# A change to a kernel

A Trainium2 kernel in Tile. Each change is traced through the code before it is run; then its result is given, and at the end why.

## The inputs

From the reference program:

~~~python
D_MODEL = 1024
BATCH = 1
SEQ = 1024
DEPTH = 1
MIX_WIDTH = D_MODEL
CONV_WIDTH = MIX_WIDTH // 2
FFT_WIDTH = MIX_WIDTH - CONV_WIDTH
GROUP_DIM = 64
CONV_HEADS = CONV_WIDTH // GROUP_DIM
FFT_GROUPS = FFT_WIDTH // GROUP_DIM
IN_PROJ_WIDTH = 3 * CONV_WIDTH + FFT_WIDTH
CONV_K = 3
MEM_LEN = 256
XATTN_HEADS = 4
XATTN_HEAD_DIM = D_MODEL // XATTN_HEADS
N_EXPERTS = 32
TOP_K = 4
D_EXPERT = D_MODEL
SWIGLU_LIMIT = 7.0
SWIGLU_ALPHA = 1.702
ROW_BLOCK = 128
EPS = 1e-5
kernel_name = "hymba_conv_fnet_xmem_moe_encoder"
_drawn_inputs = setup_inputs
def setup_inputs(seed: int = 0) -> dict:
    key = jax.random.key(seed)
    ks = jax.random.split(key, 24)
    f32 = jnp.float32
    def nrm(k, shape, scale):
        return jax.random.normal(k, shape, f32) * scale
    def gain(k, shape):
        return 1.0 + 0.02 * jax.random.normal(k, shape, f32)
    L = DEPTH
    return {
        "x": nrm(ks[0], (BATCH, SEQ, D_MODEL), 1.0),
        "mem": nrm(ks[1], (BATCH, MEM_LEN, D_MODEL), 1.0),
        "norm_mix": gain(ks[2], (L, D_MODEL)),
        "w_in": nrm(ks[3], (L, D_MODEL, IN_PROJ_WIDTH), D_MODEL ** -0.5),
        "conv_w": nrm(ks[4], (L, CONV_K, CONV_WIDTH), CONV_K ** -0.5),
        "g_conv_out": gain(ks[5], (L, CONV_WIDTH)),
        "g_fft_out": gain(ks[6], (L, FFT_WIDTH)),
        "w_out": nrm(ks[7], (L, MIX_WIDTH, D_MODEL), MIX_WIDTH ** -0.5),
        "norm_xattn": gain(ks[8], (L, D_MODEL)),
        "norm_mem": gain(ks[9], (L, D_MODEL)),
        "w_q": nrm(ks[10], (L, D_MODEL, D_MODEL), D_MODEL ** -0.5),
        "w_k": nrm(ks[11], (L, D_MODEL, D_MODEL), D_MODEL ** -0.5),
        "w_v": nrm(ks[12], (L, D_MODEL, D_MODEL), D_MODEL ** -0.5),
        "w_o": nrm(ks[13], (L, D_MODEL, D_MODEL), D_MODEL ** -0.5),
        "norm_ffn": gain(ks[14], (L, D_MODEL)),
        "w_router": nrm(ks[15], (L, D_MODEL, N_EXPERTS), D_MODEL ** -0.5),
        "b_router": nrm(ks[16], (L, N_EXPERTS), 0.01),
        "w_gate_up": nrm(ks[17], (L, N_EXPERTS, D_MODEL, 2 * D_EXPERT), D_MODEL ** -0.5),
        "b_gate_up": nrm(ks[18], (L, N_EXPERTS, 2 * D_EXPERT), 0.02),
        "w_down": nrm(ks[19], (L, N_EXPERTS, D_EXPERT, D_MODEL), D_EXPERT ** -0.5),
        "b_down": nrm(ks[20], (L, N_EXPERTS, D_MODEL), 0.02),
        "norm_final": gain(ks[21], (D_MODEL,)),
    }
def setup_inputs(seed=0):
    import zlib
    import numpy as np
    out = dict(_drawn_inputs(seed))
    spreads = {}
    factors = {'norm_xattn': 6.783,
     'norm_mem': 4.567,
     'b_gate_up': 20.724,
     'b_down': 23.789,
     'norm_final': 7.56,
     'norm_ffn': 5.135,
     'b_router': 6.892}
    for name, (base, spread) in spreads.items():
        noise = np.random.default_rng([zlib.crc32(name.encode()), seed]).standard_normal(out[name].shape)
        drawn = base * np.exp(spread * noise) if base else spread * noise
        out[name] = __import__('jax').numpy.asarray(drawn.astype(out[name].dtype))
    for name, factor in factors.items():
        out[name] = (out[name] * factor).astype(out[name].dtype)
    return out
~~~

## The kernel

This version passes the check below. Parts that the changes do not touch are left out, as marked.

~~~python
from contextlib import ExitStack
import numpy as np
import concourse.bass as bass
import concourse.tile as tile
from concourse import mybir
from concourse.bass import ds
from concourse._compat import with_exitstack
F32 = mybir.dt.float32
F32R = mybir.dt.float32r
BF16 = mybir.dt.bfloat16
I32 = mybir.dt.int32
U32 = mybir.dt.uint32
AF = mybir.ActivationFunctionType
ALU = mybir.AluOpType
AX = mybir.AxisListType
P = 128
S = 1024
D = 1024
KT = D // P
H2 = 512
HF = 256
NE = 32
ESTR = S + P
EPS = 1e-5
LIMIT = 7.0
ALPHA = 1.702
N64 = 2
N32 = 18
STATIC = NE - 1
EARLY = 6
NBLK = 64
RAWS = 9
HELD = 6
AHEAD = 4
V_GMIX, V_GXA, V_GMEM, V_GFFN, V_GC, V_GF, V_CW = 0, 8, 16, 24, 32, 36, 40
C_ID, C_TRI, C_COS, C_SIN, C_ALT = 0, 128, 256, 384, 512
def rem_rows(r):
    if r < N64 or r == STATIC:
        return 64
    return 32 if r < N32 else 0
def rank_order():
    heavy, light = list(range(N32)), list(range(N32, STATIC))
    n, nl = len(heavy) + len(light), len(light)
    order = [STATIC]
    for i in range(n):
        order.append(light.pop(0) if (i + 1) * nl // n > i * nl // n else heavy.pop(0))
    return order
@with_exitstack
def kernel_body(ctx: ExitStack, tc: tile.TileContext, A, out, dbg=None):
    nc = tc.nc
    PS = bass.MemoryType.PSUM
    cp = ctx.enter_context(tc.tile_pool(name="cp", bufs=1))
    dp = ctx.enter_context(tc.tile_pool(name="dp", bufs=1, space=bass.MemoryType.DRAM))
    mp = ctx.enter_context(tc.tile_pool(name="mp", bufs=1))
    mmp = ctx.enter_context(tc.tile_pool(name="mmp", bufs=4, space=PS))
    tpp = ctx.enter_context(tc.tile_pool(name="tpp", bufs=2, space=PS))
    smp = ctx.enter_context(tc.tile_pool(name="smp", bufs=2, space=PS))
    ordered = ExitStack()
    ordered.enter_context(tc.manual_schedule())
    def mm_bank(name="mm"):
        return mmp.tile([P, H2], F32, name=name, tag="mm")
    def tp_bank(name="tp"):
        return tpp.tile([P, H2], F32, name=name, tag="tp")
    def sm_bank(name="sm"):
        return smp.tile([P, H2], F32, name=name, tag="sm")
    def s8(name, shape, dt=F32):
        return mp.tile(list(shape), dt, name=name, tag="s8", bufs=20)
    def s4(name, shape, dt=F32):
        return mp.tile(list(shape), dt, name=name, tag="s4", bufs=7)
    def t2(name, shape=(P, H2), dt=F32):
        return mp.tile(list(shape), dt, name=name, tag="t2", bufs=6)
    def small(name, shape, dt=F32, bufs=1):
        return mp.tile(list(shape), dt, name=name, bufs=bufs)
    def dump(name, ap):
        if dbg and name in dbg:
            nc.gpsimd.dma_start(out=dbg[name], in_=ap)
    def f(ap):
        return ap.bitcast(F32)
    def rsqrt(dst, v, tmp):
        nc.vector.tensor_scalar(tmp.bitcast(I32), v.bitcast(I32), 1, None, op0=ALU.logical_shift_right)
        nc.vector.tensor_scalar(dst.bitcast(I32), tmp.bitcast(I32), -1.0, float(0x5F3759DF), op0=ALU.mult, op1=ALU.add)
        for _ in range(3):
            nc.vector.scalar_tensor_tensor(tmp, dst, v, dst, op0=ALU.mult, op1=ALU.mult)
            nc.vector.tensor_scalar(tmp, tmp, -0.5, 1.5, op0=ALU.mult, op1=ALU.add)
            nc.vector.tensor_tensor(dst, dst, tmp, op=ALU.mult)
    def split(src, dh, dl, scale=None):
        if scale is None:
            nc.scalar.activation(dh, src, AF.Copy)
            nc.vector.tensor_tensor(dl, src, f(dh), op=ALU.subtract)
        else:
            nc.scalar.activation(dh, src, AF.Copy, scale=scale)
            nc.vector.scalar_tensor_tensor(dl, src, scale, f(dh), op0=ALU.mult, op1=ALU.subtract)
    fill = []
    def mm3(ps, pairs, start=True, stop=True):
        n = len(pairs)
        for i, ((lh, ll), (rh, rl)) in enumerate(pairs):
            nc.tensor.matmul(ps, lh, rh, start=start and i == 0, stop=False)
            nc.tensor.matmul(ps, lh, rl, start=False, stop=False)
            nc.tensor.matmul(ps, ll, rh, start=False, stop=stop and i == n - 1)
            if fill:
                fill.pop(0)()
    def sum_cols(srcs):
        b = sm_bank("colps")
        k = 0
        for src in srcs:
            for j in range(src.shape[-1] // P):
                def one(k=k, s=src[:, j * P:(j + 1) * P]):
                    nc.tensor.matmul(b[:, k:k + 1], s, ones[:, 0:1], start=True, stop=True)
                fill.append(one)
                k += 1
        return b[:, :k]
# ... lines 112 to 124 left out
    def rms_diag(c):
        k = c.shape[-1]
        dg = t2("dg")
        nc.vector.tensor_tensor(dg[:, :k * P].rearrange("p (k t) -> p k t", k=k), ident[:, None, :].to_broadcast([P, k, P]),
                                c[:, :, None].to_broadcast([P, k, P]), op=ALU.mult)
        return dg[:, :k * P]
    def rms_row(dg, dst):
        ps = sm_bank("rowps")[:, :dg.shape[-1]]
        nc.tensor.matmul(ps, ones, dg, start=True, stop=True)
        nc.scalar.activation(dst, ps, AF.Copy)
    def sq_acc(src, acc, first, eng=nc.vector):
        n = src.shape[-1]
        if first:
            nc.scalar.activation(acc, src, AF.Square)
        else:
            q = t2("sq")
            nc.scalar.activation(q[:, :n], src, AF.Square)
            eng.tensor_tensor(acc, acc, q[:, :n], op=ALU.add)
    acc_d = dp.tile([S + P, D], F32, name="acc_d")
    h_d = dp.tile([S + P, D], F32, name="h_d")
    x1_d = dp.tile([2, KT, P, H2], F32, name="x1_d")
    tab_d = dp.tile([NE * ESTR, 2], I32, name="tab_d")
    ov_d = dp.tile([NBLK, 2], I32, name="ov_d")
    hs = [slice(h * H2, (h + 1) * H2) for h in range(2)]
# ... lines 149 to 156 left out
    def load_w(n, pieces=1, between=None):
        while len(raws) < min(n, len(specs)):
            src, kt = specs[len(raws)]
            raw = s4("wraw", [P, kt, S // kt])
            m = kt // pieces
            for q in range(pieces):
                nc.sync.dma_start(out=raw[:, q * m:(q + 1) * m], in_=src[:, q * m:(q + 1) * m])
                if between:
                    between(q)
            raws.append(raw)
    def split_part(raw, t, q, m):
        split(raw[:, q * m:(q + 1) * m], t[0][:, q * m:(q + 1) * m], t[1][:, q * m:(q + 1) * m])
    def new_part(i):
        kt = raws[i].shape[1]
        parts.append((s4("wh", [P, kt, S // kt], F32R), s4("wl", [P, kt, S // kt], F32R)))
        return parts[-1]
    def split_w(n):
        while len(parts) < min(n, len(specs)):
            i = len(parts)
            split_part(raws[i], new_part(i), 0, raws[i].shape[1])
    def next_w(ahead=1):
        i = used[0]
        used[0] += 1
        load_w(i + 2 + ahead)
        split_w(i + 1 + ahead)
        return parts[i]
    vec = cp.tile([P, 52], F32, name="vec")
    nc.scalar.dma_start(out=vec, in_=A["vec"])
    cst = cp.tile([P, 2 * P], F32, name="cst")
    ident = cst[:, C_ID:C_ID + P]
    ones = cp.tile([P, P], F32, name="ones")
    nc.vector.memset(ones, 1.0)
    nc.scalar.activation(ones[:, 0:1], ones[:, 0:1], AF.Copy)
    brt = cp.tile([P, NE], F32, name="brt")
    iot = cp.tile([P, NE], F32, name="iot")
    iote = cp.tile([P, NE], F32, name="iote")
    ioti = cp.tile([P, NE], I32, name="ioti")
    tri = cp.tile([P, P], BF16, name="tri")
    oneb = cp.tile([P, P], BF16, name="oneb")
    msum = cp.tile([P, NE], F32, name="msum")
    msb = cp.tile([P, NE], BF16, name="msb")
    tokid = cp.tile([P, 8], I32, name="tokid")
    eid = cp.tile([64, 8], F32, name="eid")
    jd = cp.tile([P, 2], F32, name="jd")
    def consts():
        nc.scalar.dma_start(out=brt, in_=A["b_router"].partition_broadcast(P))
        nc.scalar.dma_start(out=eid, in_=A["eid"])
        nc.scalar.dma_start(out=jd, in_=A["jd"])
        nc.gpsimd.iota(ioti, pattern=[[1, NE]], base=0, channel_multiplier=0)
        nc.gpsimd.iota(tokid, pattern=[[P, 8]], base=P, channel_multiplier=1)
        nc.vector.tensor_copy(iot, ioti)
        nc.vector.tensor_scalar(iote, iot, float(ESTR), None, op0=ALU.mult)
        nc.vector.tensor_copy(tri, cst[:, C_TRI:C_TRI + P])
        nc.vector.memset(oneb, 1.0)
        nc.vector.memset(msum, 0.0)
        nc.vector.memset(msb, 0.0)
# ... lines 213 to 216 left out
    def xk(h, k):
        return xh[h][k // 4][:, k % 4, :], xl[h][k // 4][:, k % 4, :]
    def load_x(h, g):
        for q in range(4):
            nc.sync.dma_start(out=xraw[h][g][:, q, :], in_=A["xT"][h, g * 4 + q])
    def split_x(h, kk):
        g, k = kk // 4, kk % 4
        split(xraw[h][g][:, k, :], xh[h][g][:, k, :], xl[h][g][:, k, :], scale=vec[:, V_GMIX + kk:V_GMIX + kk + 1])
    def sum_x(h, kk, sx):
        sq_acc(xraw[h][kk // 4][:, kk % 4, :], sx, kk == 0)
    def z_mm(w, h, bank=mm_bank):
        ps = bank()
        mm3(ps, [((w[0][:, k, :], w[1][:, k, :]), xk(h, k)) for k in range(KT)])
        return ps
    uT = [s8(f"uT{h}", [P, 4, H2]) for h in range(2)]
    def u_out(ps, ct, h):
        nc.vector.tensor_tensor(uT[h][:, ct, :], ps, row1[:, h, :], op=ALU.mult)
# ... lines 234 to 247 left out
    pu = [z_mm(w0, 0)]
# ... lines 249 to 278 left out
    AB = []
# ... lines 280 to 309 left out
    def fold_pe(ct):
        if not AB:
            AB.extend([[s8(f"ab{i}{q}", [P, 4, H2], F32R) for q in range(2)] for i in range(2)])
        th, tl = folds[ct][:, :4, :], folds[ct][:, 4:, :]
        for i in range(2):
            ps = mm_bank()
            for j in range(4):
                s = slice((j % 2) * P, (j % 2 + 1) * P)
                mm3(ps[:, j * P:(j + 1) * P], [((th[:, 2 * i + j // 2, s], tl[:, 2 * i + j // 2, s]),
                                                (chd[:, i, 0, :], chd[:, i, 1, :]))])
            split(ps, AB[i][0][:, ct, :], AB[i][1][:, ct, :])
# ... lines 321 to 354 left out
    def nothing():
        pass
    def fold_first():
        for i in range(2):
            split(cs[i], chd[:, i, 0, :], chd[:, i, 1, :])
        fold_dve(0)
    def fold_next(ct):
        def go():
            fold_pe(ct)
            if ct < 3:
                fold_dve(ct + 1)
        return go
    dtab = []
    def dft_tables():
        dtab.extend([s8("dth", [P, 8, HF], F32R), s8("dtl", [P, 8, HF], F32R)])
        for i in range(4):
            raw = t2("dtr")
            nc.sync.dma_start(out=raw, in_=A["dft"][:, i * H2:(i + 1) * H2])
            rv = raw.rearrange("p (a b) -> p a b", a=2)
            split(rv, dtab[0][:, 2 * i:2 * i + 2, :], dtab[1][:, 2 * i:2 * i + 2, :])
# ... lines 375 to 378 left out
    def mem_k(k):
        return mraw[0][:, k, :] if k < 4 else mraw[k // 2 - 1][:, k % 2, :]
    def load_mem():
        mraw.append(s4("memr", [P, 4, HF]))
        nc.sync.dma_start(out=mraw[0], in_=A["memT"][:, 0:4, :])
        for g in range(2):
            mraw.append(t2("memr2", [P, 2, HF]))
            nc.sync.dma_start(out=mraw[1 + g], in_=A["memT"][:, 4 + 2 * g:6 + 2 * g, :])
    mem = {}
    def mem_squares():
        mq = mem["q"] = t2("mq", [P, 2, HF])
        for k in range(KT):
            nc.scalar.activation(mq[:, min(k, 1), :], mem_k(k), AF.Square)
            if k:
                nc.vector.tensor_tensor(mq[:, 0, :], mq[:, 0, :], mq[:, 1, :], op=ALU.add)
    def mem_rms():
        mem["r"] = rms_diag(rms_cols(sum_cols([mem["q"][:, 0, :]]), D))
    def mem_norm():
        mq = mem["q"]
        rms_row(mem["r"], mq[:, 1, :])
        for k in range(KT):
            nc.vector.scalar_tensor_tensor(mem_k(k), mem_k(k), vec[:, V_GMEM + k:V_GMEM + k + 1], mq[:, 1, :],
                                           op0=ALU.mult, op1=ALU.mult)
# ... lines 402 to 405 left out
    def seq_mm(ct):
        sb = []
        for i in range(2):
            ps = mm_bank()
            for j in range(2):
                mm3(ps[:, j * HF:(j + 1) * HF],
                    [((AB[i][0][:, ct, (2 * j + nt) * P:(2 * j + nt + 1) * P], AB[i][1][:, ct, (2 * j + nt) * P:(2 * j + nt + 1) * P]),
                      (dtab[0][:, (2 * i + j) * 2 + nt, :], dtab[1][:, (2 * i + j) * 2 + nt, :])) for nt in range(2)])
            sb.append(ps)
        return sb
# ... lines 416 to 447 left out
    def mem_mm():
        wh, wl = next_w()
        ps = tp_bank()
        mm3(ps[:, :HF], [((wh[:, k, :], wl[:, k, :]), (mh[:, k, :], ml[:, k, :])) for k in range(KT)])
        return ps
    def mem_out(j, ps):
        if j < KT:
            split(ps[:, :HF], kth[:, j, :], ktl[:, j, :])
        else:
            nc.scalar.activation(vT[:, j - KT, :], ps[:, :HF], AF.Copy)
    sq = {0: sq0[0], 1: sq0[1]}
    ps = {}
# ... lines 460 to 462 left out
        ps[j] = mem_mm()
# ... lines 464 to 501 left out
    def logit_scale():
        rs = rms_cols(sum_cols(row4), D, 256.0)
        nrs = small("nrs", [P, 8])
        nc.vector.tensor_scalar(nrs, rs, -1.0, None, op0=ALU.mult)
        sc.extend([rs, nrs])
    pT, late = [], []
    def flush():
        while late:
            late.pop(0)()
# ... lines 511 to 513 left out
        for hh in range(2):
# ... lines 515 to 527 left out
        st = small("st", [P, 8], bufs=4)
# ... lines 529 to 550 left out
            def back(pr=pr, h=h, tsl=tsl):
                if pt[h] is None:
                    pt[h] = (s8(f"pth{hp}{h}", [P, 4, H2], F32R), s8(f"ptl{hp}{h}", [P, 4, H2], F32R))
                tb = tp_bank()
                for j in range(4):
                    nc.tensor.transpose(tb[:, j * P:(j + 1) * P], pr[:, j * P:(j + 1) * P], ident)
                split(tb.rearrange("p (a b) -> p a b", a=4), pt[h][0][:, :, tsl], pt[h][1][:, :, tsl])
# ... lines 558 to 560 left out
    def split_v(t):
        if t == 5:
            vt.extend([s8("vth", [P, KT, HF], F32R), s8("vtl", [P, KT, HF], F32R)])
        if t >= 5 and t < 7:
            s = slice((t - 5) * 4, (t - 4) * 4)
            split(vT[:, s, :], vt[0][:, s, :], vt[1][:, s, :])
    M = scores_matrix(0)
    logit_scale()
    scores(0, M, lambda t: None)
    M = scores_matrix(1)
    scores(1, M, split_v)
    VW = []
# ... lines 573 to 594 left out
    gff = s4("gff", [P, D])
# ... lines 596 to 603 left out
    tiles = [dict() for _ in range(8)]
    BT = []
    def tile_a(t, x2, c0):
        T = tiles[t]
        tsl = slice(t * P - c0, t * P - c0 + P)
        T["xt"] = s4("xt", [P, D])
        T["ht"] = s4("ht", [P, D])
        T["lp"] = sm_bank("lgps")
        for q in range(2):
            tb = tp_bank()
            for j in range(4):
                nc.tensor.transpose(tb[:, j * P:(j + 1) * P], x2(q * 4 + j)[:, tsl], ident)
            nc.scalar.activation(T["xt"][:, q * H2:(q + 1) * H2], tb, AF.Copy)
        for k in range(KT):
            nc.tensor.matmul(T["lp"][:, :NE], x2(k)[:, tsl], wr[:, k, :], start=k == 0, stop=k == KT - 1)
        T["r3"] = small("r3", [P, 4], bufs=2)
        nc.scalar.activation(T["ht"], T["xt"], AF.Square, accum_out=T["r3"][:, 0:1])
    def tile_b(t):
        T = tiles[t]
        r3 = T["r3"]
        nc.vector.tensor_scalar(r3[:, 0:1], r3[:, 0:1], 1.0 / D, EPS, op0=ALU.mult, op1=ALU.add)
        rsqrt(r3[:, 1:2], r3[:, 0:1], r3[:, 2:3])
        lg = small("lg", [P, NE], bufs=2)
        nc.vector.scalar_tensor_tensor(lg, T["lp"][:, :NE], r3[:, 1:2], brt, op0=ALU.mult, op1=ALU.add)
        nc.gpsimd.tensor_scalar(T["ht"], T["xt"], r3[:, 1:2], None, op0=ALU.mult)
        nc.gpsimd.tensor_tensor(T["ht"], T["ht"], gff, op=ALU.mult)
        nc.scalar.dma_start(out=h_d[(t + 1) * P:(t + 2) * P, :], in_=T["ht"])
        w = T["w"] = small("rt", [P, 32], bufs=2)
        ix = small("rix", [P, 8], U32, bufs=2)
        nc.vector.max(out=w[:, 0:8], in_=lg)
        nc.vector.max_index(out=ix, in_max=w[:, 0:8], in_values=lg)
        nc.vector.tensor_scalar(w[:, 8:9], w[:, 0:1], -1.0, None, op0=ALU.mult)
        nc.scalar.activation(w[:, 9:13], w[:, 0:4], AF.Exp, bias=w[:, 8:9], accum_out=w[:, 13:14])
        nc.vector.tensor_copy(w[:, 16:20], ix[:, 0:4])
        oh = T["oh"] = mp.tile([P, 4, NE], F32, name="oh", tag="oh", bufs=3)
        nc.vector.tensor_tensor(oh, iot[:, None, :].to_broadcast([P, 4, NE]),
                                w[:, 16:20, None].to_broadcast([P, 4, NE]), op=ALU.is_equal)
        mk = T["mk"] = small("mk", [P, NE], bufs=2)
        nc.vector.tensor_reduce(mk, oh.rearrange("p k e -> p e k"), axis=AX.X, op=ALU.add)
        T["mkb"] = small("mkb", [P, NE], BF16, bufs=2)
        nc.vector.tensor_copy(T["mkb"], mk)
        nc.vector.reciprocal(w[:, 14:15], w[:, 13:14])
        nc.vector.tensor_scalar(w[:, 24:28], w[:, 9:13], w[:, 14:15], None, op0=ALU.mult)
        ow = mp.tile([P, 4, NE], F32, name="ow", tag="oh", bufs=3)
        nc.vector.tensor_tensor(ow, oh, w[:, 24:28, None].to_broadcast([P, 4, NE]), op=ALU.mult)
        T["wd"] = small("wd", [P, NE], bufs=2)
        nc.vector.tensor_reduce(T["wd"], ow.rearrange("p k e -> p e k"), axis=AX.X, op=ALU.add)
    def tile_c(t):
        T = tiles[t]
        ps = T["ps"] = sm_bank("posps")
        nc.tensor.matmul(ps[:, :NE], tri, T["mkb"], start=True, stop=False)
        nc.tensor.matmul(ps[:, :NE], oneb, msb, start=False, stop=True)
        nc.tensor.transpose(ps[:NE, HF:HF + P], T["wd"], ident)
        T["wdT"] = t2("wdT", [NE, P])
        nc.scalar.activation(T["wdT"], ps[:NE, HF:HF + P], AF.Copy)
    def tile_d(t):
        T = tiles[t]
        w, oh = T["w"], T["oh"]
        nc.vector.tensor_tensor(msum, msum, T["mk"], op=ALU.add)
        nc.vector.tensor_copy(msb, msum)
        sb = small("sb", [P, NE], bufs=2)
        nc.vector.tensor_tensor(sb, T["ps"][:, :NE], iote, op=ALU.add)
        nc.vector.tensor_tensor(oh, oh, sb[:, None, :].to_broadcast([P, 4, NE]), op=ALU.mult)
        nc.vector.tensor_reduce(w[:, 20:24], oh, axis=AX.X, op=ALU.add)
        sl = small("slot", [P, 4], I32, bufs=4)
        nc.vector.tensor_copy(sl, w[:, 20:24])
        pl = small("pl", [P, 4, 2], I32, bufs=4)
        nc.vector.tensor_copy(pl[:, :, 0], tokid[:, t:t + 1].to_broadcast([P, 4]))
        nc.vector.tensor_copy(f(pl[:, :, 1]), w[:, 24:28])
        spacer = small("spacer", [1, 4])
        for k in range(4):
            i = nc.gpsimd.indirect_dma_start(out=tab_d[:, :], out_offset=bass.IndirectOffsetOnAxis(ap=sl[:, k:k + 1], axis=0),
                                             in_=pl[:, k, :], in_offset=None)
            for o in scat:
                tc.declare_no_dep(i.ins, o.ins, reason="slots are distinct")
            scat.append(i)
            nc.gpsimd.memset(spacer, 0.0)
    def tile_e(t):
        T = tiles[t]
        for c in range(2):
            ps = mm_bank("bd")
            nc.tensor.matmul(ps, T["wdT"], bdn[:, hs[c]], start=True, stop=True)
            nc.vector.tensor_tensor(T["xt"][:, hs[c]], ps, T["xt"][:, hs[c]], op=ALU.add)
        nc.scalar.dma_start(out=acc_d[(t + 1) * P:(t + 2) * P, :], in_=T["xt"])
    order = rank_order()
    ready, ex = [False, False], []
    st = [None] * NE
    ch = {}
    nload, nsplit = [0], [0]
    dead = [0]
    def prologue(i):
        r = order[i]
        m = rem_rows(r)
        e = 0 if r == STATIC else nc.sync.value_load(ordr[0:1, r:r + 1], min_val=0, max_val=NE - 1)
        s = st[i] = dict(r=r, m=m, G=128 // m if m else 0, src=A["w_exp"][ds(e, 1)].rearrange("o j p f -> (o j) p f"), e=e)
        if r != STATIC:
            tables(i)
            if m:
                rem_tables(i)
    def gather(dst, src, idx, m):
        nc.gpsimd.indirect_dma_start(out=dst[:m], out_offset=None, in_=src[:, :],
                                     in_offset=bass.IndirectOffsetOnAxis(ap=idx[:m, 0:1], axis=0))
    def scatter_add(dst, idx, src):
        nc.gpsimd.indirect_dma_start(out=dst, out_offset=bass.IndirectOffsetOnAxis(ap=idx, axis=0),
                                     in_=src, in_offset=None, compute_op=ALU.add)
    def tables(i):
        s = st[i]
        s["idx"] = small("idx", [P, 2], I32, bufs=3)
        nc.sync.dma_start(out=s["idx"], in_=tab_d[ds(s["e"] * ESTR, P), :])
        s["xg"] = s4("xg", [P, D])
        gather(s["xg"], h_d if i else h_d[:(EARLY + 1) * P], s["idx"], P)
    def rem_tables(i):
        s = st[i]
        m, G = s["m"], s["G"]
        idr = s["idr"] = small("idr", [P, 2], I32, bufs=2)
        for g in range(G):
            nc.sync.dma_start(out=idr[g * m:(g + 1) * m], in_=tab_d[ds(s["e"] * ESTR + P, m), :])
        s["xgr"] = s4("xgr", [P, D])
        gather(s["xgr"], h_d, idr, m)
    def load_more():
        while nload[0] < NE * 12 and nload[0] - dead[0] < RAWS:
            q = nload[0]
            if q == NE * 12 - 12 + HELD and not ready[1]:
                return
            i, j = q // 12, q % 12
            if j == 0:
                if i and not ready[0]:
                    return
                prologue(i)
            raw = s8("raw", [P, 4, H2])
            nc.sync.dma_start(out=raw, in_=st[i]["src"][j].rearrange("p (k f) -> p k f", k=4))
            ch[q] = [raw, None, None]
            nload[0] += 1
    def split_to(n):
        while nsplit[0] < min(n, nload[0]):
            q = nsplit[0]
            c = ch[q]
            c[1], c[2] = s8("eh", [P, 4, H2], F32R), s8("el", [P, 4, H2], F32R)
            split(c[0], c[1], c[2])
            nsplit[0] += 1
            if not st[q // 12]["m"]:
                dead[0] += 1
    def glu(hdst, pg, pu, n, m):
        g, sg, u = t2("g"), t2("sg"), t2("u")
        nc.vector.tensor_scalar(g[:m, :n], pg, LIMIT, None, op0=ALU.min)
        nc.scalar.activation(sg[:m, :n], g[:m, :n], AF.Sigmoid, scale=ALPHA)
        nc.vector.tensor_scalar(u[:m, :n], pu, LIMIT, -LIMIT, op0=ALU.min, op1=ALU.max)
        nc.vector.tensor_tensor(g[:m, :n], g[:m, :n], sg[:m, :n], op=ALU.mult)
        nc.vector.scalar_tensor_tensor(hdst, u[:m, :n], 1.0, g[:m, :n], op0=ALU.add, op1=ALU.mult)
    def transpose_split(src, dst, q):
        tb = tp_bank()
        for j in range(4):
            nc.tensor.transpose(tb[:, j * P:(j + 1) * P], src(j), ident)
        tv = tb.rearrange("p (a b) -> p a b", a=4)
        split(tv, dst[:, 0, q * 4:q * 4 + 4, :], dst[:, 1, q * 4:q * 4 + 4, :])
    def x_main(i, q):
        s = st[i]
        if q == 0:
            s["xt"] = s8("xthl", [P, 2, KT, P], F32R)
        transpose_split(lambda j: s["xg"][:, (q * 4 + j) * P:(q * 4 + j + 1) * P], s["xt"], q)
    def x_rem(i):
        s = st[i]
        m = s["m"]
        xr = s["xr"] = s4("xrt", [P, KT, m])
        idf = small("idf", [P, 1], bufs=2)
        s["ids"] = small("ids", [P, 1], I32, bufs=2)
        nc.vector.tensor_copy(idf, s["idr"][:, 0:1])
        nc.vector.scalar_tensor_tensor(s["ids"], idf, float(s["G"]), jd[:, 0:1] if m == 32 else jd[:, 1:2],
                                       op0=ALU.mult, op1=ALU.add)
        tb = tp_bank()
# ... lines 774 to 789 left out
        _, wh, wl = ch[12 * i + j]
        ps = s[key]
# ... lines 792 to 810 left out
        ps = s[key]
        lhs = s["xr"] if j < 8 else s["hr"]
# ... lines 813 to 817 left out
    def glu_main(i, c):
        s = st[i]
        s[f"h{c}"] = t2("hh")
        glu(s[f"h{c}"], s[f"g{c}"], s[f"u{c}"], H2, P)
    def h_main(i, c):
        s = st[i]
        if c == 0:
            s["ht"] = s8("hthl", [P, 2, KT, P], F32R)
        transpose_split(lambda j: s[f"h{c}"][:, j * P:(j + 1) * P], s["ht"], c)
    def glu_rem(i, c):
        s = st[i]
        n = 2 * H2 // s["G"]
        s[f"hr{c}"] = t2("hr")
        glu(s[f"hr{c}"][:64, :n], s[f"r{c}"][:64, :n], s[f"r{c}"][64:, :n], n, 64)
# ... lines 832 to 837 left out
        tb = tp_bank()
        for j in range(n // P):
            nc.tensor.transpose(tb[:, j * 64:(j + 1) * 64], s[f"hr{c}"][:64, j * P:(j + 1) * P], ident[:64, :64])
        dst = s["hr"][:, c * 4:c * 4 + 4, :]
# ... lines 842 to 846 left out
    def y_main(i):
        s = st[i]
        y = s4("y", [P, D])
        for c in range(2):
            nc.scalar.activation(y[:, hs[c]], s[f"d{c}"], AF.Copy, scale=f(s["idx"][:, 1:2]))
        scatter_add(acc_d[:, :], s["idx"][:, 0:1], y)
    def y_rem(i):
        s = st[i]
        n = 2 * H2 // s["G"]
        yr = t2("yr")
        nc.scalar.activation(yr[:, :n], s["rd"][:, :n], AF.Copy, scale=f(s["idr"][:, 1:2]))
        scatter_add(acc_d.rearrange("r (b w) -> (r b) w", w=n), s["ids"], yr[:, :n])
    def expert(i, hook=None, last=False):
        s = st[i]
        m, postponed = s["m"], s["r"] == STATIC
        inline = m and not postponed
        for j in range(12):
            q = 12 * i + j
            load_more()
            if hook and j in hook:
                hook[j]()
            main_mm(i, j)
            if m and j % 2 and not (postponed and j < 8):
                rem_mm(i, j)
            if j == 3:
                glu_main(i, 0)
            if j == 4 and inline:
                glu_rem(i, 0)
            if j == 5:
                h_main(i, 0)
            if j == 6 and inline:
                h_rem(i, 0)
            if j == 7:
                glu_main(i, 1)
                if postponed:
                    x_rem(i)
                    for p in (1, 3):
                        rem_mm(i, p)
                    glu_rem(i, 0)
                    load_more()
                    for p in (5, 7):
                        rem_mm(i, p)
                    glu_rem(i, 1)
                    load_more()
                    h_rem(i, 0)
            if j == 8:
                h_main(i, 1)
                if inline:
                    glu_rem(i, 1)
            if j == 9:
                if m:
                    h_rem(i, 1)
                if i + 1 < NE:
                    x_main(i + 1, 0)
            if j == 10 and i + 1 < NE:
                x_main(i + 1, 1)
                if st[i + 1]["m"]:
                    x_rem(i + 1)
            if j == 11 and not last:
                y_main(i)
                if m:
                    y_rem(i)
            load_more()
            split_to(q + (AHEAD if j in (2, 6) else AHEAD + 1))
    def early():
        ps = sm_bank("exps")
        nc.tensor.matmul(ps[:, 0:1], oneb, msb[:, 0:1], start=True, stop=True)
        e = small("ex", [P, 1])
        nc.vector.tensor_scalar(e, ps[:, 0:1], -1.0, float(P), op0=ALU.mult, op1=ALU.add)
        nc.vector.tensor_scalar(e, e, 0.0, None, op0=ALU.max)
        nc.vector.tensor_tensor(iote[:, 0:1], iote[:, 0:1], e, op=ALU.add)
        ex.append(e)
    def bias_table():
        BT.append(s8("BT", [P, 2 * D], F32R))
        nc.vector.memset(f(BT[0]), 0.0)
        for q in range(2):
            braw = s4("braw", [64, D])
            for i in range(2):
                nc.scalar.dma_start(out=braw[i * 32:(i + 1) * 32], in_=A["b_gate_up"][:, q * D:(q + 1) * D])
            qs = slice(q * D, (q + 1) * D)
            nc.scalar.activation(BT[0][:64, qs], braw, AF.Copy)
            nc.vector.tensor_tensor(BT[0][32:64, qs], braw[32:64], f(BT[0][32:64, qs]), op=ALU.subtract)
    def x2_chunk(c0, cn, hooks):
# ... lines 930 to 937 left out
        for ft in range(KT):
# ... lines 939 to 942 left out
            V = VW[ft // 4]
# ... lines 944 to 949 left out
    def step(t, x2, c0):
        if t > 0:
            tile_c(t - 1)
        tile_a(t, x2, c0)
        if t > 0:
            tile_d(t - 1)
        tile_b(t)
        if t > 0:
            tile_e(t - 1)
# ... lines 959 to 961 left out
    def early_rows():
        tile_c(5)
        tile_d(5)
        tile_e(5)
        early()
# ... lines 967 to 983 left out
    def count_order():
        ps = sm_bank("cntps")
# ... lines 986 to 1004 left out
        ready[0] = True
# ... lines 1006 to 1012 left out
        nc.vector.tensor_scalar(sel, iob, float(P), None, op0=ALU.mult)
# ... lines 1014 to 1027 left out
        nc.vector.tensor_copy(ordr[:, NE:NE + 1], ps4[:1, 2 * NBLK:2 * NBLK + 1])
        nc.scalar.dma_start(out=ov_d.rearrange("(o b) c -> o b c", o=1), in_=lst)
        dump("ordr", ordr)
        dump("tab", tab_d)
        dump("lst", ov_d)
    def h0():
        tile_c(6)
        tile_d(6)
    def h1():
        tile_b(7)
        tile_e(6)
    def h2():
        tile_c(7)
        tile_d(7)
    def h3():
        tile_e(7)
        count_order()
    def h4():
        rem_tables(0)
    expert(0, {1: h0, 2: h1, 3: h2, 4: h3, 5: h4})
    expert(1)
    nblk = nc.values_load(ordr[0:1, NE:NE + 1], min_val=0, max_val=NBLK)
    for i in range(2, NE - 1):
        expert(i)
    ordered.close()
    with tc.For_i(0, nblk, 1) as it:
        row = small("row", [1, 2], I32)
        nc.sync.dma_start(out=row, in_=ov_d[ds(it, 1), :])
        e = nc.sync.value_load(row[0:1, 0:1], min_val=0, max_val=NE - 1)
        base = nc.sync.value_load(row[0:1, 1:2], min_val=0, max_val=NE * ESTR - P)
        idx = small("idx", [P, 2], I32, bufs=3)
        nc.sync.dma_start(out=idx, in_=tab_d[ds(base, P), :])
        x = s4("oxg", [P, D])
        gather(x, h_d, idx, P)
        xt, ht = s4("oxt", [P, KT, P]), s4("oht", [P, KT, P])
        for q in range(2):
            tb = tp_bank()
            for j in range(4):
                nc.tensor.transpose(tb[:, j * P:(j + 1) * P], x[:, (q * 4 + j) * P:(q * 4 + j + 1) * P], ident)
            nc.scalar.activation(xt[:, q * 4:q * 4 + 4, :], tb.rearrange("p (a b) -> p a b", a=4), AF.Copy)
        src = A["w_exp"][ds(e, 1)].rearrange("o j p f -> (o j) p f")
        oraw = [s8("oraw", [P, 4, H2]) for _ in range(2)]
        def prod(lhs, js, bias):
            ps = mm_bank()
            if bias is not None:
                brow = t2("brow")
                nc.sync.dma_start(out=brow[0:1], in_=A["b_gate_up"][ds(e, 1), bias:bias + H2])
                nc.tensor.matmul(ps, ones[0:1, :], brow[0:1], start=True, stop=False)
            for g in range(2):
                raw = oraw[g]
                nc.sync.dma_start(out=raw, in_=src[js[g]].rearrange("p (k f) -> p k f", k=4))
                for k in range(4):
                    nc.tensor.matmul(ps, lhs[:, g * 4 + k, :], raw[:, k, :], start=bias is None and g == 0 and k == 0,
                                     stop=g == 1 and k == 3)
            return ps
        for c in range(2):
            pg = prod(xt, (4 * c, 4 * c + 2), c * H2)
            pu = prod(xt, (4 * c + 1, 4 * c + 3), D + c * H2)
            hh = t2("hh")
            glu(hh, pg, pu, H2, P)
            tb = tp_bank()
            for j in range(4):
                nc.tensor.transpose(tb[:, j * P:(j + 1) * P], hh[:, j * P:(j + 1) * P], ident)
            nc.scalar.activation(ht[:, c * 4:c * 4 + 4, :], tb.rearrange("p (a b) -> p a b", a=4), AF.Copy)
        yo = s4("yo", [P, D])
        for c in range(2):
            pd = prod(ht, (8 + c, 10 + c), None)
            nc.scalar.activation(yo[:, hs[c]], pd, AF.Copy, scale=f(idx[:, 1:2]))
        scatter_add(acc_d[:, :], idx[:, 0:1], yo)
    ordered.enter_context(tc.manual_schedule())
    z = NE - 1
    ready[1] = True
    gfin = s4("gfin", [P, D])
    nc.scalar.dma_start(out=gfin, in_=A["norm_final"].partition_broadcast(P))
    base = s4("base", [P, D])
    gather(base, acc_d, st[z]["idx"], P)
    def norm_rows(a, q, r, eng):
        nc.scalar.activation(q, a, AF.Square, accum_out=r[:, 0:1])
        nc.vector.tensor_scalar(r[:, 0:1], r[:, 0:1], 1.0 / D, EPS, op0=ALU.mult, op1=ALU.add)
        rsqrt(r[:, 1:2], r[:, 0:1], r[:, 2:3])
        eng.tensor_scalar(a, a, r[:, 1:2], None, op0=ALU.mult)
        eng.tensor_tensor(a, a, gfin, op=ALU.mult)
    fa = []
    def final_load():
        if len(fa) < 8:
            t = len(fa)
            fa.append(s4("fa", [P, D]))
            nc.sync.dma_start(out=fa[t], in_=acc_d[(t + 1) * P:(t + 2) * P, :])
    def final(t):
        def go():
            if t == 0:
                final_load()
                final_load()
            final_load()
            norm_rows(fa[t], s4("fq", [P, D]), small("fr", [P, 4], bufs=4), nc.gpsimd)
            nc.sync.dma_start(out=out[(t + 1) * P:(t + 2) * P, :], in_=fa[t])
        return go
    expert(z, {j + 2: final(j) for j in range(8)}, last=True)
    s = st[z]
    for c in range(2):
        nc.vector.scalar_tensor_tensor(base[:, hs[c]], s[f"d{c}"], f(s["idx"][:, 1:2]), base[:, hs[c]], op0=ALU.mult, op1=ALU.add)
    norm_rows(base, s4("fq", [P, D]), small("fr", [P, 4], bufs=4), nc.vector)
    nc.gpsimd.indirect_dma_start(out=out[:, :], out_offset=bass.IndirectOffsetOnAxis(ap=s["idx"][:, 0:1], axis=0),
                                 in_=base, in_offset=None)
    ordered.close()
def _tables():
    n = np.arange(256)
    tabs = []
    for fn in (np.cos, np.sin):
        for e in range(2):
            t = fn(2.0 * np.pi * ((n[:, None] * (2 * n[None, :] + e)) % S) / S).astype(np.float32)
            tabs.append(t.reshape(2, P, 256).transpose(1, 0, 2).reshape(P, H2))
    dft = np.concatenate(tabs, axis=1)
    c = np.arange(P)
    same = (c[:, None] // 64) == (c[None, :] // 64)
    a64 = 2.0 * np.pi * (((c[:, None] % 64) * (c[None, :] % 64)) % 64) / 64
    cst = np.zeros((P, 768), np.float32)
    cst[:, C_ID:C_ID + P] = np.eye(P)
    cst[:, C_TRI:C_TRI + P] = c[:, None] < c[None, :]
    cst[:, C_COS:C_COS + P] = np.where(same, np.cos(a64), 0.0) / 256.0
    cst[:, C_SIN:C_SIN + P] = np.where(same, np.sin(a64), 0.0) / 256.0
    cst[:, C_ALT:C_ALT + 256] = np.where(n % 2, -1.0, 1.0)[None, :]
    eid = np.zeros((64, 8), np.float32)
    e = np.arange(64) % NE
    eid[:, 0] = e
    eid[:, 1] = e != 0
    eid[:, 2] = np.where(e == 0, -64.0, 0.0)
    eid[:, 3] = [P + rem_rows(r) for r in e]
    eid[:, 4] = e == 0
    jd = np.stack([c // 32, c // 64], 1).astype(np.float32)
    return dict(dft=dft, cst=cst, eid=eid, jd=jd)
def _cols(w, n):
    return w.reshape(w.shape[0] // P, P, w.shape[1] // n, n).transpose(2, 1, 0, 3)
def _heads(w):
    return w.reshape(4, 2, P, 2, H2).transpose(0, 3, 2, 1, 4)
def layout(inputs):
    a = {k: np.asarray(v) for k, v in inputs.items()}
    def col(v):
        return v.reshape(-1, P).T
# ... lines 1167 to 1186 left out
def kernel(**inputs):
# ... lines 1188 to 1191 left out
    for name, a in layout(inputs).items():
        arrays[f"in_{name}"] = a
        args[name] = nc.dram_tensor(f"in_{name}", a.shape, mybir.dt.from_np(a.dtype), kind="ExternalInput").ap()
    res = nc.dram_tensor("out_dram", (S + P, D), F32, kind="ExternalOutput").ap()
# ... lines 1196 to 1200 left out
~~~

## The check

Each version is built for the chip and then run in the instruction-level simulator with its race detector on. The run must end, and the outputs must be finite and agree with the reference within bounds. A version can fail by a data race, a semaphore race, a deadlock, NaN or inf, wrong values, a read of memory that it has not written, or a refusal by the build. The simulator fills memory that was never written with NaN and refuses most reads of bytes that still belong to an earlier tile. Tile gives a tile its slot at its first write; tiles of one tag take their slots in the order in which the code first writes them, while other ready work may be reordered; a deadlock over slots is found when the kernel is built.

## Change 1, to the kernel above

~~~diff
--- before.py
+++ after.py
@@ -30,7 +30,7 @@
 EARLY = 6
 NBLK = 64
 RAWS = 9
-HELD = 6
+BEYOND = 4
 AHEAD = 4
 V_GMIX, V_GXA, V_GMEM, V_GFFN, V_GC, V_GF, V_CW = 0, 8, 16, 24, 32, 36, 40
 C_ID, C_TRI, C_COS, C_SIN, C_ALT = 0, 128, 256, 384, 512
@@ -80,7 +80,11 @@
         nc.vector.tensor_scalar(tmp.bitcast(I32), v.bitcast(I32), 1, None, op0=ALU.logical_shift_right)
         nc.vector.tensor_scalar(dst.bitcast(I32), tmp.bitcast(I32), -1.0, float(0x5F3759DF), op0=ALU.mult, op1=ALU.add)
         for _ in range(3):
-            nc.vector.scalar_tensor_tensor(tmp, dst, v, dst, op0=ALU.mult, op1=ALU.mult)
+            if v.shape[-1] == 1:
+                nc.vector.scalar_tensor_tensor(tmp, dst, v, dst, op0=ALU.mult, op1=ALU.mult)
+            else:
+                nc.vector.tensor_tensor(tmp, dst, dst, op=ALU.mult)
+                nc.vector.tensor_tensor(tmp, tmp, v, op=ALU.mult)
             nc.vector.tensor_scalar(tmp, tmp, -0.5, 1.5, op0=ALU.mult, op1=ALU.add)
             nc.vector.tensor_tensor(dst, dst, tmp, op=ALU.mult)
     def split(src, dh, dl, scale=None):
@@ -625,8 +629,7 @@
         rsqrt(r3[:, 1:2], r3[:, 0:1], r3[:, 2:3])
         lg = small("lg", [P, NE], bufs=2)
         nc.vector.scalar_tensor_tensor(lg, T["lp"][:, :NE], r3[:, 1:2], brt, op0=ALU.mult, op1=ALU.add)
-        nc.gpsimd.tensor_scalar(T["ht"], T["xt"], r3[:, 1:2], None, op0=ALU.mult)
-        nc.gpsimd.tensor_tensor(T["ht"], T["ht"], gff, op=ALU.mult)
+        nc.vector.scalar_tensor_tensor(T["ht"], T["xt"], r3[:, 1:2], gff, op0=ALU.mult, op1=ALU.mult)
         nc.scalar.dma_start(out=h_d[(t + 1) * P:(t + 2) * P, :], in_=T["ht"])
         w = T["w"] = small("rt", [P, 32], bufs=2)
         ix = small("rix", [P, 8], U32, bufs=2)
@@ -686,7 +689,7 @@
             nc.vector.tensor_tensor(T["xt"][:, hs[c]], ps, T["xt"][:, hs[c]], op=ALU.add)
         nc.scalar.dma_start(out=acc_d[(t + 1) * P:(t + 2) * P, :], in_=T["xt"])
     order = rank_order()
-    ready, ex = [False, False], []
+    ready, ex = [False], []
     st = [None] * NE
     ch = {}
     nload, nsplit = [0], [0]
@@ -723,8 +726,6 @@
     def load_more():
         while nload[0] < NE * 12 and nload[0] - dead[0] < RAWS:
             q = nload[0]
-            if q == NE * 12 - 12 + HELD and not ready[1]:
-                return
             i, j = q // 12, q % 12
             if j == 0:
                 if i and not ready[0]:
@@ -1047,87 +1048,105 @@
     expert(0, {1: h0, 2: h1, 3: h2, 4: h3, 5: h4})
     expert(1)
     nblk = nc.values_load(ordr[0:1, NE:NE + 1], min_val=0, max_val=NBLK)
+    def beyond():
+        ordered.close()
+        with tc.For_i(0, nblk, 1) as it:
+            row = small("row", [1, 2], I32)
+            nc.sync.dma_start(out=row, in_=ov_d[ds(it, 1), :])
+            e = nc.sync.value_load(row[0:1, 0:1], min_val=0, max_val=NE - 1)
+            base = nc.sync.value_load(row[0:1, 1:2], min_val=0, max_val=NE * ESTR - P)
+            idx = small("idx", [P, 2], I32, bufs=3)
+            nc.sync.dma_start(out=idx, in_=tab_d[ds(base, P), :])
+            x = s4("oxg", [P, D])
+            gather(x, h_d, idx, P)
+            xt, ht = s4("oxt", [P, KT, P]), s4("oht", [P, KT, P])
+            for q in range(2):
+                tb = tp_bank()
+                for j in range(4):
+                    nc.tensor.transpose(tb[:, j * P:(j + 1) * P], x[:, (q * 4 + j) * P:(q * 4 + j + 1) * P], ident)
+                nc.scalar.activation(xt[:, q * 4:q * 4 + 4, :], tb.rearrange("p (a b) -> p a b", a=4), AF.Copy)
+            src = A["w_exp"][ds(e, 1)].rearrange("o j p f -> (o j) p f")
+            oraw = [s8("oraw", [P, 4, H2]) for _ in range(2)]
+            def prod(lhs, js, bias):
+                ps = mm_bank()
+                if bias is not None:
+                    brow = s4("brow", [1, H2])
+                    nc.sync.dma_start(out=brow, in_=A["b_gate_up"][ds(e, 1), bias:bias + H2])
+                    nc.tensor.matmul(ps, ones[0:1, :], brow, start=True, stop=False)
+                for g in range(2):
+                    raw = oraw[g]
+                    nc.sync.dma_start(out=raw, in_=src[js[g]].rearrange("p (k f) -> p k f", k=4))
+                    for k in range(4):
+                        nc.tensor.matmul(ps, lhs[:, g * 4 + k, :], raw[:, k, :], start=bias is None and g == 0 and k == 0,
+                                         stop=g == 1 and k == 3)
+                return ps
+            for c in range(2):
+                pg = prod(xt, (4 * c, 4 * c + 2), c * H2)
+                pu = prod(xt, (4 * c + 1, 4 * c + 3), D + c * H2)
+                hh = t2("hh")
+                glu(hh, pg, pu, H2, P)
+                tb = tp_bank()
+                for j in range(4):
+                    nc.tensor.transpose(tb[:, j * P:(j + 1) * P], hh[:, j * P:(j + 1) * P], ident)
+                nc.scalar.activation(ht[:, c * 4:c * 4 + 4, :], tb.rearrange("p (a b) -> p a b", a=4), AF.Copy)
+            yo = x
+            for c in range(2):
+                pd = prod(ht, (8 + c, 10 + c), None)
+                nc.scalar.activation(yo[:, hs[c]], pd, AF.Copy, scale=f(idx[:, 1:2]))
+            scatter_add(acc_d[:, :], idx[:, 0:1], yo)
+        ordered.enter_context(tc.manual_schedule())
     for i in range(2, NE - 1):
-        expert(i)
-    ordered.close()
-    with tc.For_i(0, nblk, 1) as it:
-        row = small("row", [1, 2], I32)
-        nc.sync.dma_start(out=row, in_=ov_d[ds(it, 1), :])
-        e = nc.sync.value_load(row[0:1, 0:1], min_val=0, max_val=NE - 1)
-        base = nc.sync.value_load(row[0:1, 1:2], min_val=0, max_val=NE * ESTR - P)
-        idx = small("idx", [P, 2], I32, bufs=3)
-        nc.sync.dma_start(out=idx, in_=tab_d[ds(base, P), :])
-        x = s4("oxg", [P, D])
-        gather(x, h_d, idx, P)
-        xt, ht = s4("oxt", [P, KT, P]), s4("oht", [P, KT, P])
-        for q in range(2):
-            tb = tp_bank()
-            for j in range(4):
-                nc.tensor.transpose(tb[:, j * P:(j + 1) * P], x[:, (q * 4 + j) * P:(q * 4 + j + 1) * P], ident)
-            nc.scalar.activation(xt[:, q * 4:q * 4 + 4, :], tb.rearrange("p (a b) -> p a b", a=4), AF.Copy)
-        src = A["w_exp"][ds(e, 1)].rearrange("o j p f -> (o j) p f")
-        oraw = [s8("oraw", [P, 4, H2]) for _ in range(2)]
-        def prod(lhs, js, bias):
-            ps = mm_bank()
-            if bias is not None:
-                brow = t2("brow")
-                nc.sync.dma_start(out=brow[0:1], in_=A["b_gate_up"][ds(e, 1), bias:bias + H2])
-                nc.tensor.matmul(ps, ones[0:1, :], brow[0:1], start=True, stop=False)
-            for g in range(2):
-                raw = oraw[g]
-                nc.sync.dma_start(out=raw, in_=src[js[g]].rearrange("p (k f) -> p k f", k=4))
-                for k in range(4):
-                    nc.tensor.matmul(ps, lhs[:, g * 4 + k, :], raw[:, k, :], start=bias is None and g == 0 and k == 0,
-                                     stop=g == 1 and k == 3)
-            return ps
-        for c in range(2):
-            pg = prod(xt, (4 * c, 4 * c + 2), c * H2)
-            pu = prod(xt, (4 * c + 1, 4 * c + 3), D + c * H2)
-            hh = t2("hh")
-            glu(hh, pg, pu, H2, P)
-            tb = tp_bank()
-            for j in range(4):
-                nc.tensor.transpose(tb[:, j * P:(j + 1) * P], hh[:, j * P:(j + 1) * P], ident)
-            nc.scalar.activation(ht[:, c * 4:c * 4 + 4, :], tb.rearrange("p (a b) -> p a b", a=4), AF.Copy)
-        yo = s4("yo", [P, D])
-        for c in range(2):
-            pd = prod(ht, (8 + c, 10 + c), None)
-            nc.scalar.activation(yo[:, hs[c]], pd, AF.Copy, scale=f(idx[:, 1:2]))
-        scatter_add(acc_d[:, :], idx[:, 0:1], yo)
-    ordered.enter_context(tc.manual_schedule())
+        expert(i, {BEYOND: beyond} if i == NE - 2 else None)
     z = NE - 1
-    ready[1] = True
-    gfin = s4("gfin", [P, D])
-    nc.scalar.dma_start(out=gfin, in_=A["norm_final"].partition_broadcast(P))
-    base = s4("base", [P, D])
-    gather(base, acc_d, st[z]["idx"], P)
-    def norm_rows(a, q, r, eng):
-        nc.scalar.activation(q, a, AF.Square, accum_out=r[:, 0:1])
-        nc.vector.tensor_scalar(r[:, 0:1], r[:, 0:1], 1.0 / D, EPS, op0=ALU.mult, op1=ALU.add)
-        rsqrt(r[:, 1:2], r[:, 0:1], r[:, 2:3])
-        eng.tensor_scalar(a, a, r[:, 1:2], None, op0=ALU.mult)
-        eng.tensor_tensor(a, a, gfin, op=ALU.mult)
-    fa = []
+    fa, fr = [], []
+    fin = {}
+    def scale_cols(r, n):
+        nc.vector.tensor_scalar(r[:, 0, :n], r[:, 0, :n], 1.0 / D, EPS, op0=ALU.mult, op1=ALU.add)
+        rsqrt(r[:, 1, :n], r[:, 0, :n], r[:, 2, :n])
     def final_load():
-        if len(fa) < 8:
-            t = len(fa)
-            fa.append(s4("fa", [P, D]))
-            nc.sync.dma_start(out=fa[t], in_=acc_d[(t + 1) * P:(t + 2) * P, :])
-    def final(t):
+        gfin = fin["g"] = s4("gfin", [P, D])
+        nc.scalar.dma_start(out=gfin, in_=A["norm_final"].partition_broadcast(P))
+        base = fin["base"] = s4("base", [P, D])
+        gather(base, acc_d, st[z]["idx"], P)
+        for q in range(4):
+            fa.append(s8("fa", [P, 2, D]))
+            nc.sync.dma_start(out=fa[q], in_=acc_d[(2 * q + 1) * P:(2 * q + 3) * P, :].rearrange("(a p) d -> p a d", a=2))
+    def final_squares(u):
         def go():
-            if t == 0:
-                final_load()
-                final_load()
-            final_load()
-            norm_rows(fa[t], s4("fq", [P, D]), small("fr", [P, 4], bufs=4), nc.gpsimd)
-            nc.sync.dma_start(out=out[(t + 1) * P:(t + 2) * P, :], in_=fa[t])
+            fr.append(small("fr", [P, 3, 4], bufs=2))
+            for t in range(4):
+                nc.scalar.activation(t2("fq", [P, D], BF16), fa[2 * u + t // 2][:, t % 2, :], AF.Square, accum_out=fr[u][:, 0, t:t + 1])
         return go
-    expert(z, {j + 2: final(j) for j in range(8)}, last=True)
-    s = st[z]
-    for c in range(2):
+    def final_cols(u):
+        return lambda: scale_cols(fr[u], 4)
+    def final_store(q):
+        def go():
+            for a in range(2):
+                t = (q % 2) * 2 + a
+                nc.vector.scalar_tensor_tensor(fa[q][:, a, :], fa[q][:, a, :], fr[q // 2][:, 1, t:t + 1], fin["g"], op0=ALU.mult, op1=ALU.mult)
+            nc.sync.dma_start(out=out[(2 * q + 1) * P:(2 * q + 3) * P, :].rearrange("(a p) d -> p a d", a=2), in_=fa[q])
+        return go
+    def last_add(c):
+        s, base = st[z], fin["base"]
+        if c == 0:
+            fin["r"] = small("fr", [P, 3, 4], bufs=2)
+        r = fin["r"]
         nc.vector.scalar_tensor_tensor(base[:, hs[c]], s[f"d{c}"], f(s["idx"][:, 1:2]), base[:, hs[c]], op0=ALU.mult, op1=ALU.add)
-    norm_rows(base, s4("fq", [P, D]), small("fr", [P, 4], bufs=4), nc.vector)
-    nc.gpsimd.indirect_dma_start(out=out[:, :], out_offset=bass.IndirectOffsetOnAxis(ap=s["idx"][:, 0:1], axis=0),
+        nc.scalar.activation(t2("fq", [P, D], BF16)[:, :H2], base[:, hs[c]], AF.Square, accum_out=r[:, 0, 2 + c:3 + c])
+    def seq(*fs):
+        def go():
+            for g in fs:
+                g()
+        return go
+    expert(z, {2: final_load, 4: final_squares(0), 5: seq(final_cols(0), final_store(0)), 6: final_store(1),
+               8: final_squares(1), 9: seq(final_cols(1), final_store(2)), 10: final_store(3),
+               11: lambda: last_add(0)}, last=True)
+    last_add(1)
+    base, r = fin["base"], fin["r"]
+    nc.vector.tensor_tensor(r[:, 0, 0:1], r[:, 0, 2:3], r[:, 0, 3:4], op=ALU.add)
+    scale_cols(r, 1)
+    nc.vector.scalar_tensor_tensor(base, base, r[:, 1, 0:1], fin["g"], op0=ALU.mult, op1=ALU.mult)
+    nc.gpsimd.indirect_dma_start(out=out[:, :], out_offset=bass.IndirectOffsetOnAxis(ap=st[z]["idx"][:, 0:1], axis=0),
                                  in_=base, in_offset=None)
     ordered.close()
 def _tables():
~~~

### Trace

1. Hunks in order.
- `HELD` becomes `BEYOND = 4`.
- `rsqrt`: a branch for `v` wider than one column.
- `tile_b`: two GpSimd ops become one VectorE op on `ht`, `xt`, `gff`.
- `ready` shrinks to one flag.
- `load_more` loses the hold at q = 378: tag s8 (20 slots), tile `raw`.
- The overflow loop moves into `beyond()`, a hook of expert 30 at j = 4. `brow` moves from t2 to s4 and `yo = x`. It touches tags s8, s4, t2, mm (4 banks), tp, `idx` (3).
- The tail is rewritten: `fa` in s8 as [P, 2, D], `fr` [P, 3, 4] with bufs 2, `fq` BF16 in t2, `last_add`.

2. `rsqrt` and `tile_b`. Width 1 takes the old line. Width 4 forms dst·dst·v, the same product. `r[:, 0, :4]`, `r[:, 1, :4]`, `r[:, 2, :4]` are disjoint and start at partition 0. In `tile_b` all operands lie in SBUF and (xt·r)·gff is unchanged. `ready[1]` has no printed reader left.

3. Remainders near the end. `rank_order` has n = 31, nl = 13. Light is taken when (i+1)·13//31 > i·13//31. At i = 29 that is 12 > 12, false, so heavy. At i = 30 it is 13 > 12, so light. At i = 28, 377//31 = 12 > 364//31 = 11, light. `order[k]` comes from i = k−1. Expert 30 is thus the last heavy rank, 17, with m = 32; experts 29 and 31 have m = 0.

4. PSUM at the hook. The loop is scheduled as one unit, so tiles live across it keep their slots. The hook runs at j = 4 before `main_mm(30, 4)`. `glu_main(i, 0)` at j = 3 has read `g0` and `u0`. `rem_mm` ran at j = 1 and 3, and `glu_rem(i, 0)` reads `r0` at j = 4 after the hook, so `r0` stays live. Its pool is in the left-out lines of `rem_mm`. If it is mm, three banks stay free; the body needs `pg` and `pu` together, two. If it is tp, one bank is free and the body holds one `tb` at a time. Either case fits.

5. s8 across the loop, new position. Does the body find two slots for `oraw`? Chunks of expert 30 are q = 360..371. The end of j = 3 calls `split_to(363 + 5)`, so chunks up to 367 are split. Chunks 364..367 hold `eh`/`el`: 8 tiles. Raw tiles in flight are bounded by `nload - dead < RAWS`: at most 9. With m = 32, `dead` rises in the left-out `rem_mm`. If it covers 360..363, the raws 364..372 are live, 9 tiles. `BT` adds 1, and `xthl` of expert 30 adds 1, since chunks 4..7 still need it. `hthl` is first written at j = 5. Total 8 + 9 + 1 + 1 = 19, leaving one slot.

6. Comparison with the passing constant. Before, at the end of expert 30: `split_to(376)`, chunks 372..375 give 8 tiles. With m = 0, dead = 376; raws 376, 377 are live under the hold, 2 tiles. `BT` and `xthl` give 12 total. Without the hold the raws would run to 383, 8 tiles, total 18, two free. So the old hold was not at the edge; the count at the new position is one higher because nine raws are outstanding and unreleased.

7. Does the body need both `oraw` at once? `oraw = [s8("oraw", ...) for _ in range(2)]` is made once per trip, and every `prod` call rewrites `oraw[0]` then `oraw[1]`. `oraw[0]` is written in the first `prod` and read again in the sixth. `oraw[1]` is first written inside the first `prod`. Both are live together. With 19 held, `oraw[1]` waits for a release that only instructions after the loop give.

8. Test of the count against the `load_more` at the head of j = 4: `load_more()` precedes the hook. If `rem_mm(30, 1)` and `rem_mm(30, 3)` each retire two raws, dead = 364 and nload = 373, as in step 5. If `dead` lagged, the live raws are at most nine, since `nload - dead < RAWS` bounds them. The raws 364..367 are split but read later by `rem_mm` only if it uses the raw copy; `split_to` leaves `dead` alone when m is set, which points to that reading. The end of the stream (384) does not cut the nine. The count 19 rests on `BT` being read by the experts; its name and `bias_table` show the gate-up bias, with the reader in left-out `main_mm`. Expert 31 needs that bias, so it outlives the loop.

9. A correction to check: is `xthl` [P, 2, 8, 128] fp32 an s8 tile? `s["xt"] = s8("xthl", ...)`, yes, 8 KiB. In steady state at j = 4, after `main_mm`, `split_to(364 + 5)` asks two more tiles for chunk 368, after 364's pair is freed. At j = 5 `hthl` arrives: 8 + 9 + 1 + 1 + 1 = 20, before `rem_mm(5)` frees raws. This matches `bufs=20` with `RAWS = 9` as a tight fit, and `AHEAD` at j = 2, 6 as relief. The count agrees with the passing constants, so one free slot at j = 4 stands.

10. s4 across the loop (7 slots). nload = 373 means `prologue(31)` ran: `xg` of expert 31 is live until j = 9, 10. `xrt` of expert 30 is live. The body holds `x` to the end, `xt`, `ht`, `brow`: 2 + 4 = 6 of 7. `idx`: experts 30 and 31 plus the loop's, 3 of 3. These fit.

11. Tail, briefly. Expert 31, j = 2: dead = nsplit = 378, raws 378..383 are 6, pairs 374..377 are 8, `BT`, `xthl`: 16, plus four `fa` = 20. `split_to(374 + 4)` adds nothing at j = 2. j = 3: pairs 376, 377 remain after the matmuls, so chunk 378, 379 fit. The third `fr` is written at j = 11, after `fr[0]`'s last read at j = 6. `fq` is 2 KiB, the t2 size. `last_add(0)` reads `d0` before `main_mm(31, 11)`; chunks 8, 10 feed c = 0 by `(8 + c, 10 + c)`, so `d0` is complete. The scatter into `out` follows the stores under tracked order. No fault appears here.

12. Weighing. The first and only fault found is the s8 shortage: 19 of 20 slots are held across the loop and the body needs two at once. Releases lie after the loop, so the wait is a cycle on every schedule, found at build. The uncertainty is one slot, resting on the unseen `dead` updates. The forecast is a deadlock over slots.

Verdict before the run: it deadlocks (chance of passing: 33 in 100).

### Result

The version deadlocked.

~~~text
DeadlockException: Deadlock detected!
Tile oxg_17704 (needed by I-17670, BassTileLoopBlock from kernel.py::1053) is waiting for a slot of tag 's4' of pool 'mp' (bufs=7); only 2 of that tag's slots are held (by xg_17655, xrt_17491), but this control-flow block can't start until as many are free as its body uses.
If the tiles on a line above must be live at the same time, raise bufs= for their tag or give some of them another tag.
  line 1215, in kernel: with tile.TileContext(nc) as tc:
~~~

## Trying a fix

The message says `oxg` waits for tag `s4` (bufs=7): only `xg` and `xrt` are held, yet the loop cannot start until its body's share is free. The body writes `oxg`, `oxt`, `oht` and, in four biased `prod` calls, four `brow` tiles: seven tiles against five free slots. The hook at j = 4 of expert 30 set this off: `xg` waits for `x_main(31)` at j = 9 and 10, `xrt` for later `rem_mm` calls, all after the loop. There `s["h0"]` also holds a t2 slot and, likely, a remainder bank is live, while s8 has at most one slot for two `oraw`. A repair must start the loop where these are released. Moving only `brow` would leave the others, so the hook moves to the head of expert 31.

~~~diff
--- before.py
+++ after.py
@@ -31,5 +31,5 @@
 NBLK = 64
 RAWS = 9
-BEYOND = 4
+BEYOND = 0
 AHEAD = 4
 V_GMIX, V_GXA, V_GMEM, V_GFFN, V_GC, V_GF, V_CW = 0, 8, 16, 24, 32, 36, 40
@@ -1097,5 +1097,5 @@
         ordered.enter_context(tc.manual_schedule())
     for i in range(2, NE - 1):
-        expert(i, {BEYOND: beyond} if i == NE - 2 else None)
+        expert(i)
     z = NE - 1
     fa, fr = [], []
@@ -1139,5 +1139,5 @@
                 g()
         return go
-    expert(z, {2: final_load, 4: final_squares(0), 5: seq(final_cols(0), final_store(0)), 6: final_store(1),
+    expert(z, {BEYOND: beyond, 2: final_load, 4: final_squares(0), 5: seq(final_cols(0), final_store(0)), 6: final_store(1),
                8: final_squares(1), 9: seq(final_cols(1), final_store(2)), 10: final_store(3),
                11: lambda: last_add(0)}, last=True)
~~~

At j = 0 of expert 31 `xg`, `xrt`, `h0` and the banks of expert 30 have had their last use, so s4 offers all seven slots. The risk is s8: pairs 372..375 hold 8, raws 376..383 hold 8, `BT` and `xthl` hold 2, leaving exactly the two that `oraw` needs. At j = 2 the four `fa` fill s8 to 20. Both counts fit without spare, and the rewritten tail has not run yet. Chance of passing: 80 in 100.

The patched version passed the check.

The run confirms that the moved hook ends the deadlock and that the loop and the four `fa` get their slots; it does not show that no slot is spare, and it was not run on a chip. The patch cures the fault and gives up the loop's place inside expert 30. "A repair must start the loop where these are released" is too strong: one `brow` per trip gives s4 four tiles against five free slots, though t2, likely s8 and perhaps a bank would need mending too. No run tested the s8 and t2 claims alone; s8 and the bank rest on left-out lines.

## Why change 1 failed

The rule is in the message: the loop block starts only when as many slots of a tag are free as its body uses. That demand is not the peak of live tiles, since about four s4 tiles live together were refused five free slots. It is likely capped at `bufs`: the version before the change passed with twelve t2 tiles in the body against six slots. Its body had four s4 tiles, with `brow` in t2, and its loop stood between experts.

The same rule likely gives second faults that the first hid, none of them run alone. At the hook's old place the body's eight t2 tiles ask for all six slots while `h0` holds one. Its two `oraw` ask for two s8 slots where one is likely free.

On a chip. The build stops while the instructions are being ordered, so no program exists and nothing reaches a chip.

The trace in hindsight. The outcome was forecast rightly, but the message names s4, while steps 5, 7 and 12 blamed s8. That shortage is likely real but was never reported.

Step 10 is false in "These fit" for s4: "2 + 4 = 6 of 7" is the peak of live tiles, while by the tiles that the body makes, four `brow` among them, the sum is 2 + 7 = 9.

Step 9 is false in "before `rem_mm(5)` frees raws": `rem_mm` precedes `h_main` at j = 5; 20 is reached at the end of that trip.

Step 4's "Either case fits" used peak liveness and is likely false: the body makes six mm tiles and four `tb` tiles, so it would ask for every bank of either tag. Where `r0` lies is in left-out lines, and the patched version, which runs the loop with `r0` released, does not test it.

Steps 5 and 8 rested on `rem_mm`. The held `xg` indicates that q = 372 was reached, so `dead` was at least 364, as assumed. Tag t2 across the loop was never counted.

To carry over. When a `tc.For_i` block moves to a point where tiles that its body does not use, and only such tiles, hold slots across it, count for every tag each tile the body makes, helper calls included, cap the count at `bufs`, and compare that with `bufs` minus the slots held at that point.
